# A change to a kernel

A Trainium2 kernel in Tile for eight cores. Each change is traced through the code before it is run; then its result is given, and at the end why.

## The inputs

From the reference program:

~~~python
D_MODEL = 1024
BATCH = 1
SEQ = 512
DEPTH = 1
PLE_DIM = 256
N_ATT_HEADS = 8
ATT_HEAD_DIM = 64
ATT_WIDTH = N_ATT_HEADS * ATT_HEAD_DIM
KV_RANK = 128
N_IDX_HEADS = 8
IDX_HEAD_DIM = 64
TOPK_MAX = 256
Q_BLOCK = 128
D_CONV = 512
CONV_GROUPS = 8
CONV_K = 3
D_FF = 2816
FFN_CONV_K = 3
N_BRANCHES = 2
LN_EPS = 1e-5
DEEPNORM_ALPHA = (2.0 * DEPTH) ** 0.25
DEEPNORM_BETA = (8.0 * DEPTH) ** -0.25
IN_SPLITS = (ATT_WIDTH, KV_RANK, N_IDX_HEADS * IDX_HEAD_DIM, IDX_HEAD_DIM, N_IDX_HEADS,
             D_CONV, D_CONV, D_CONV, D_MODEL, D_MODEL)
IN_WIDTH = sum(IN_SPLITS)
kernel_name = "hybrid_dsa_shortconv_convffn_deepnorm_ple"
~~~

The reference program's inputs, by name, type and shape, before any split over the cores:

~~~text
x: bfloat16 [1, 512, 1024]
p: bfloat16 [1, 1, 512, 256]
ln_emb_g: bfloat16 [1024]
ln_emb_b: bfloat16 [1024]
w_in: bfloat16 [1, 1024, 4808]
b_gate: bfloat16 [1, 2, 1024]
kv_norm_g: bfloat16 [1, 128]
w_uk: bfloat16 [1, 8, 128, 64]
w_uv: bfloat16 [1, 8, 128, 64]
k_idx_ln_g: bfloat16 [1, 64]
k_idx_ln_b: bfloat16 [1, 64]
mix_conv_w: bfloat16 [1, 3, 512]
mix_conv_b: bfloat16 [1, 512]
w_br_att: bfloat16 [1, 512, 1024]
w_br_conv: bfloat16 [1, 512, 1024]
w_o: bfloat16 [1, 1024, 1024]
ln1_g: bfloat16 [1, 1024]
ln1_b: bfloat16 [1, 1024]
w_ffn_up: bfloat16 [1, 1024, 5632]
ffn_conv_w: bfloat16 [1, 3, 5632]
ffn_conv_b: bfloat16 [1, 5632]
w_ffn_down: bfloat16 [1, 2816, 1024]
w_ple_gate: bfloat16 [1, 1024, 1024]
b_ple_gate: bfloat16 [1, 1024]
w_ple: bfloat16 [1, 256, 1024]
ln2_g: bfloat16 [1, 1024]
ln2_b: bfloat16 [1, 1024]
~~~

## The kernel

This version passes the check below. Parts that the changes do not touch are left out, as marked.

~~~python
import numpy as np
import ml_dtypes
from concourse import mybir
import concourse.bass as bass
BF = mybir.dt.bfloat16
F32 = mybir.dt.float32
FH = mybir.dt.float16
ACTF = mybir.ActivationFunctionType
OP = mybir.AluOpType
AX = mybir.AxisListType
D = 1024
ALPHA = 2.0 ** 0.25
EPS = 1e-5
NEG = -1e30
RG = [list(range(8))]
def input_shard_spec():
    tok = ("core_a", "core_b", "hbm")
    return {
        "x": (None, tok, None),
        "p": (None, None, tok, None),
    }
def kernel(tc, ins, outs):
    nc = tc.nc
    out = outs[0]
    pe, act, dve, pool, sp = nc.tensor, nc.scalar, nc.vector, nc.gpsimd, nc.sync
# ... lines 26 to 36 left out
    with tc.sbuf_pool(name="sb", bufs=1) as sb, tc.sbuf_pool(name="wk", bufs=2) as wk, \
            tc.psum_pool(name="ps", bufs=4) as psb, tc.psum_pool(name="pss", bufs=3) as pss, \
            tc.psum_pool(name="pst", bufs=1) as pst:
        def big(name):
            return psb.tile([128, 512], F32, name=name, tag="big")
        def small(name, shape=(128, 512), dt=F32):
            return pss.tile(list(shape), dt, name=name, tag="small")
        def tpt(name, shape, dt=BF):
            return pst.tile(list(shape), dt, name=name, tag="tp")
        def ld(o, i):
            return sp.dma_start(out=o, in_=i)
        H0 = sb.tile([128, 8, 512], FH, name="H0")
        KC = sb.tile([128, 8, 192], FH, name="KC")
        GA = sb.tile([128, 8, 2, 64], BF, name="GA")
        CY = sb.tile([64, 8, 64], BF, name="CY")
        H1 = [sb.tile([128, 8, 256], BF, name=f"H1{j}") for j in range(2)]
        E = [sb.tile([128, 8, 256], BF, name=f"E{j}") for j in range(2)]
        OG = sb.tile([64, 8, D], BF, name="OG")
        with tc.collective(replica_groups=RG,
                           shared_outs=[t[:] for t in (H0, KC, GA, CY, H1[0], H1[1], E[0], E[1], OG)], sems=9) as cc, \
                tc.manual_schedule():
            sems = list(cc.sems)
            def gather(dst, src):
                s = sems.pop(0)
                inc = cc.remote_dma_broadcast_einops(dst[:], src, remote_sem=s, repeat="R p f -> S p R f")
                cc.wait_inc(s, inc, acquire=[dst[:]])
            def a2a(dst, src):
                s = sems.pop(0)
                inc = cc.remote_dma_broadcast_einops(dst, src, remote_sem=s, rearrange="R P S F -> S P R F")
                cc.wait_inc(s, inc, acquire=[dst])
            mhalf = sb.tile([128, 2], F32, name="mhalf")
            dve.memset(mhalf[:], -0.5)
            def rstd(o, i, n, f):
                dve.tensor_scalar(out=i, in0=i, scalar1=EPS, scalar2=None, op0=OP.add)
                pool.tensor_tensor(out=o, in0=i, in1=mhalf[0:n, 0:f], op=OP.pow)
            r8 = lambda v: v.rearrange("(k p) -> k p", p=128)
            x_sb = sb.tile([64, D], BF, name="x_sb")
            ld(x_sb[:], ins["x"][0])
            idf = sb.tile([128, 256], F32, name="idf")
            PR = sb.tile([32, 128], BF, name="PR")
# ... lines 77 to 84 left out
            wkq = sb.tile([128, 8, 712], BF, name="wkq", tag="WA")
            w_in = ins["w_in"][0].rearrange("(k p) c -> p k c", p=128)
            for j in range(4):
                ld(wkq[:, 2 * j:2 * j + 2], w_in[:, 2 * j:2 * j + 2, 512:1224])
            mk_sb = sb.tile([128, 256], BF, name="mk_sb")
            ld(mk_sb[:], c_mk[bass.ds(pid, 1)].rearrange("o p s -> (o p) s"))
            wqa = sb.tile([128, 8, 512], BF, name="wqa", tag="WB")
            for j in range(2):
                ld(wqa[:, 4 * j:4 * j + 4], w_in[:, 4 * j:4 * j + 4, 0:512])
            wz = sb.tile([128, 512], BF, name="wz")
            dve.memset(wz[:], 0.0)
            def keep_warm(n, alloc):
                for _ in range(n):
                    d = alloc("wm")
                    pe.matmul(d[:], wz[:, 0:128], wz[:], start=True, stop=True)
            tpw = lambda name: tpt(name, [128, 512], F32)
            keep_warm(12, big)
            warm = sb.tile([128, 1], F32, name="warm")
            dve.memset(warm[:], 0.0)
            act.activation(out=warm[:], in_=warm[:], func=ACTF.Tanh)
            onec = sb.tile([128, 1], BF, name="onec")
            dve.memset(onec[:], 1.0 / 1024.0)
            oner = sb.tile([1, 64], BF, name="oner")
            dve.memset(oner[:], 1.0)
            DL = sb.tile([65, 2, 64], FH, name="DL")
            dve.memset(DL[64:65, 0, :], 0.0)
            dve.memset(DL[64:65, 1, :], 1.0)
            INF = 3.0e38
            srt = sb.tile([128, 129], F32, name="srt")
            mn = sb.tile([128, 130], F32, name="mn")
            dve.memset(mn[:, 129:130], NEG * 0.1)
            dve.memset(srt[:, 0:1], INF)
            PQ = sb.tile([64, 128], BF, name="PQ")
            dve.memset(PQ[:], 0.0)
            PF = sb.tile([32, 352], BF, name="PF")
            dve.memset(PF[:], 0.0)
            qh = sb.tile([128, 4, 128], FH, name="qh")
            ql = sb.tile([128, 4, 128], FH, name="ql")
            pool.memset(qh[:], 0.0)
            pool.memset(ql[:], 0.0)
            qaT = sb.tile([128, 4, 128], FH, name="qaT")
            pool.memset(qaT[:], 0.0)
            cu = wk.tile([64, 514], F32, name="cu", tag="gu")
            pool.memset(cu[:, 0:2], 0.0)
            ib = sb.tile([128, 128], BF, name="ib")
            idh = sb.tile([128, 128], FH, name="idh")
            I2 = sb.tile([128, 64], BF, name="I2")
            dup = sb.tile([128, 2, 128], BF, name="dup")
            st = sb.tile([64, 2, 6], F32, name="st")
            for j in range(2):
                dve.bn_stats(out=st[:, j, :], in_=x_sb[:, 512 * j:512 * j + 512])
            mv = sb.tile([64, 2], F32, name="mv")
            dve.bn_aggr(out=mv[:], in_=st[:].rearrange("p a b -> p (a b)"))
            rs0 = sb.tile([64, 1], F32, name="rs0")
            rstd(rs0[:], mv[:, 1:2], 64, 1)
            pool.tensor_copy(idh[:], idf[:, 0:128])
            xn = sb.tile([64, D], F32, name="xn", tag="WD")
# ... lines 142 to 153 left out
            PV = sb.tile([128, 32], F32, name="PV")
# ... lines 155 to 159 left out
            h0f = sb.tile([128, 8, 64], F32, name="h0f")
            h0g = sb.tile([128, 8, 64], F32, name="h0g", tag="T1")
            h0T = sb.tile([128, 8, 64], FH, name="h0T")
            h0l = sb.tile([128, 8, 64], FH, name="h0l")
            bcv = lambda V, c0, n=8: V[:, c0:c0 + n].unsqueeze(2).to_broadcast([128, n, 64])
            K4 = (slice(0, 4), slice(4, 8))
            for j in range(2):
                dve.tensor_tensor(out=h0g[:, K4[j]], in0=tpx[:, K4[j]], in1=bcv(PV, 4 * j, 4), op=OP.mult)
            for j in range(2):
                dve.tensor_tensor(out=h0f[:, K4[j]], in0=h0g[:, K4[j]], in1=bcv(PV, 8 + 4 * j, 4), op=OP.add)
                act.copy(h0T[:, K4[j]], h0f[:, K4[j]])
            for j in range(2):
                dve.tensor_tensor(out=h0l[:, K4[j]], in0=h0f[:, K4[j]], in1=h0T[:, K4[j]], op=OP.subtract)
            gather(H0, h0T[:].rearrange("p k t -> p (k t)"))
            hs = (h0T, h0l)
            pk = small("pk", (64, 512))
            for k in range(8):
                pe.matmul(pk[:, 0:128], h0T[:, k, :], wkq[:, k, 0:128], start=(k == 0), stop=(k == 7))
            for j in range(16):
                pe.matmul(pk[:, 128:192], hs[j // 8][:, j % 8, :], wkq[:, j % 8, 640:704], start=(j == 0), stop=(j == 15))
            mvv = sb.tile([64, 3], F32, name="mvv")
            sqj = sb.tile([64, 128], BF, name="sqj")
            act.activation(out=sqj[:], in_=pk[:, 0:128], func=ACTF.Square, scale=128.0 ** -0.5, accum_out=mvv[:, 2:3])
            st2 = sb.tile([64, 6], F32, name="st2")
            dve.bn_stats(out=st2[:], in_=pk[:, 128:192])
            dve.bn_aggr(out=mvv[:, 0:2], in_=st2[:])
            rs2 = sb.tile([64, 2], F32, name="rs2")
            rstd(rs2[:], mvv[:, 1:3], 64, 2)
            pw = small("pw", (128, 8))
            for h in range(2):
                for j in range(16):
                    pe.matmul(pw[64 * h:64 * h + 64, :], hs[j // 8][:, j % 8, :], wkq[:, j % 8, 704:712],
                              start=(j == 0), stop=(j == 15))
            pq = small("pq", (128, 4, 64))
            def qidx(t):
                for j in range(16):
                    pe.matmul(pq[:, t, :], wkq[:, j % 8, 128 + 128 * t:256 + 128 * t], hs[j // 8][:, j % 8, :],
                              start=(j == 0), stop=(j == 15))
            qidx(0)
            qidx(1)
            kn = sb.tile([64, 2, 64], F32, name="kn")
            dve.tensor_scalar(out=kn[:], in0=pk[:, 128:192].unsqueeze(1).to_broadcast([64, 2, 64]),
                              scalar1=mvv[:, 0:1], scalar2=rs2[:, 0:1], op0=OP.subtract, op1=OP.mult)
            cn = sb.tile([64, 128], FH, name="cn")
            act.activation(out=cn[:], in_=pk[:, 0:128], func=ACTF.Copy, scale=rs2[:, 1:2])
            tpk = big("tpk")
            pe.transpose(tpk[:, 0:64], kn[:].rearrange("p a b -> p (a b)"), idf[0:64, 0:64])
            tpc = tpt("tpc", [128, 64], FH)
            pe.transpose(tpc[:], cn[:], idh[0:64, 0:64])
            kc = sb.tile([128, 3, 64], FH, name="kc")
            kf = sb.tile([128, 64], F32, name="kf")
            dve.tensor_scalar(out=kf[:], in0=tpk[:, 0:64], scalar1=col(17), scalar2=col(18), op0=OP.mult, op1=OP.add)
            dve.tensor_copy(kc[:, 0, :], kf[:])
            act.copy(kc[:, 2, :], tpc[:])
            klast = dve.tensor_tensor(out=kc[:, 1, :], in0=kf[:], in1=kc[:, 0, :], op=OP.subtract)
            gather(KC, kc[:].rearrange("p a t -> p (a t)"))
            kTs = (KC[:, :, 0:64], KC[:, :, 64:128])
            cTa = KC[:, :, 128:192]
            qidx(2)
            qidx(3)
            held = [klast]
            def ldh(o, i):
                d = sp.dma_start(out=o, in_=i)
                if held:
                    tc.add_manual_dep(d.ins, held.pop().ins.name,
                                      mybir.DependencyInfo(mybir.DependencyClass.Sync, mybir.DependencyReason.DATA),
                                      reason="exchange first")
            wgt = sb.tile([128, 2, 8, 128], BF, name="wgt")
            wcv = sb.tile([128, 3, 8, 64], BF, name="wcv")
            wuk = sb.tile([128, 8, 64], BF, name="wuk")
            wuv = sb.tile([128, 8, 64], BF, name="wuv")
# ... lines 231 to 242 left out
            p_sb = sb.tile([64, 256], BF, name="p_sb")
            ld(p_sb[:], ins["p"][0, 0])
            wpl = sb.tile([128, 2, D], BF, name="wpl")
            ld(wpl[:], ins["w_ple"][0].rearrange("(k p) c -> p k c", p=128))
            wbc = sb.tile([64, 8, D], BF, name="wbc", tag="WC")
# ... lines 248 to 250 left out
            wba = sb.tile([128, 4, D], BF, name="wba", tag="WD")
# ... lines 252 to 254 left out
            wo = sb.tile([128, 8, D], BF, name="wo")
# ... lines 256 to 258 left out
            wsel = sb.tile([128, 4], F32, name="wsel")
            wsc = float(8 ** -0.5 * 64 ** -0.5)
            pwv = pw[:].rearrange("p (a b) -> p a b", b=2)
            dve.tensor_scalar(out=wsel[0:64, :], in0=pwv[0:64, :, 0], scalar1=wsc, scalar2=None, op0=OP.mult)
            dve.tensor_scalar(out=wsel[64:128, :], in0=pwv[64:128, :, 1], scalar1=wsc, scalar2=None, op0=OP.mult)
            Df = sb.tile([128, 4, 64], F32, name="Df")
            Dh = sb.tile([128, 4, 64], BF, name="Dh")
            Dl = sb.tile([128, 4, 64], FH, name="Dl")
            pool.tensor_tensor(out=Df[:], in0=I2[:].unsqueeze(1).to_broadcast([128, 4, 64]),
                               in1=wsel[:].unsqueeze(2).to_broadcast([128, 4, 64]), op=OP.mult)
            pool.tensor_copy(Dh[:], Df[:])
            pool.tensor_tensor(out=Dl[:], in0=Df[:], in1=Dh[:], op=OP.subtract)
            for h in range(2):
                a, z = 64 * h, 64 * h + 64
                act.copy(qh[a:z, :, a:z], pq[a:z])
                dve.tensor_tensor(out=ql[a:z, :, a:z], in0=pq[a:z], in1=qh[a:z, :, a:z], op=OP.subtract)
            rh = sb.tile([128, 4, 512], BF, name="rh", tag="T5")
            rw = sb.tile([128, 4, 512], FH, name="rw", tag="T6")
            psc = small("psc", (128, 256))
            def raw(t):
                pr = big("pr")
                pe.matmul(pr[:], qh[:, t, :], kTs[0], start=True, stop=False)
                pe.matmul(pr[:], qh[:, t, :], kTs[1], start=False, stop=False)
                pe.matmul(pr[:], ql[:, t, :], kTs[0], start=False, stop=True)
                act.activation(out=rh[:, t, :], in_=pr[:], func=ACTF.Relu)
                dve.scalar_tensor_tensor(out=rw[:, t, :], in0=pr[:], scalar=0.0, in1=rh[:, t, :], op0=OP.max, op1=OP.subtract)
            def hsum(t, lo):
                for h in range(2):
                    o = psc[64 * h:64 * h + 64, :]
                    c = slice(256 * h, 256 * h + 256)
                    if lo:
                        pe.matmul(o, Dh[:, t, :], rw[:, t, c], start=False, stop=(t == 3))
                    else:
                        pe.matmul(o, Dh[:, t, :], rh[:, t, c], start=False, stop=False)
                        pe.matmul(o, Dl[:, t, :], rh[:, t, c], start=False, stop=False)
            for h in range(2):
                pe.matmul(psc[64 * h:64 * h + 64, :], ib[:, 64 * h:64 * h + 64], mk_sb[:], start=True, stop=False)
            for t in range(4):
                raw(t)
            for t in range(4):
                hsum(t, 0)
# ... lines 300 to 302 left out
            sc = sb.tile([128, 256], F32, name="sc")
            act.copy(sc[:], psc[:])
            cur = psc
            for r in range(16):
                dve.max(out=srt[:, 1 + 8 * r:9 + 8 * r], in_=cur[:])
                if r < 15:
                    nxt = wk.tile([128, 256], F32, name="nxt")
                    dve.match_replace(out=nxt[:], in_to_replace=srt[:, 1 + 8 * r:9 + 8 * r], in_values=cur[:], imm_value=-INF)
                    cur = nxt
            pqa = small("pqa", (128, 4, 64))
            for t in range(4):
                for k in range(8):
# ... lines 315 to 317 left out
            PW = sb.tile([128, 64], F32, name="PW")
            PC = sb.tile([128, 3, 32], F32, name="PC")
# ... lines 320 to 322 left out
            hb = sb.tile([128, 2], F32, name="hb")
            act.activation(out=hb[:], in_=PW[:, 40:42], func=ACTF.Copy, scale=0.5)
            gsc = sb.tile([128, 1], F32, name="gsc")
            act.activation(out=gsc[:], in_=col(16), func=ACTF.Copy, scale=0.125)
            cvs = []
            for j in (1, 2, 0):
# ... lines 329 to 331 left out
                cv = wk.tile([64, 512], F32, name=f"cv{j}", tag=("ua0", "ua1", "sg")[j])
# ... lines 333 to 335 left out
            wukT = sb.tile([128, 4, 128], BF, name="wukT")
# ... lines 337 to 344 left out
            qlT = sb.tile([128, 512], FH, name="qlT")
            act.activation(out=qlT[:], in_=pql[:].rearrange("p h q -> p (h q)"), func=ACTF.Copy, scale=gsc[:])
            ca = wk.tile([64, 512], F32, name="ca", tag="ua0")
            act.activation(out=ca[:], in_=cu[:, 2:514], func=ACTF.Identity, scale=PW[0:64, 44:45], bias=PW[0:64, 45:46])
            cb = wk.tile([64, 512], F32, name="cb", tag="ua1")
            act.activation(out=cb[:], in_=cu[:, 1:513], func=ACTF.Copy, scale=PW[0:64, 43:44])
            cd = wk.tile([64, 512], F32, name="cd", tag="sg")
# ... lines 352 to 354 left out
            cy = sb.tile([64, 512], BF, name="cy")
# ... lines 356 to 358 left out
            GL = [sb.tile([65, D], BF, name=f"GL{j}") for j in range(2)]
# ... lines 360 to 362 left out
            bpg = sb.tile([1, D], BF, name="bpg")
            ld(bpg[:], ins["b_ple_gate"][:])
            wup = sb.tile([128, 2, 8, 352], BF, name="wup", tag="WA")
# ... lines 366 to 370 left out
            wdn = sb.tile([128, 3, D], BF, name="wdn", tag="WB")
# ... lines 372 to 374 left out
            wpg = sb.tile([128, 8, D], BF, name="wpg", tag="WC")
# ... lines 376 to 381 left out
            pTs = sb.tile([128, 2, 64], BF, name="pTs")
# ... lines 383 to 392 left out
            gs = sb.tile([128, 8, 2, 64], BF, name="gs")
            for j in range(2):
# ... lines 395 to 397 left out
                gt = wk.tile([128, 512], BF, name="gt")
                act.activation(out=gt[:], in_=pg[:], func=ACTF.Tanh, scale=0.5, bias=hb[:, j:j + 1])
                pool.tensor_scalar(out=gs[:, :, j, :], in0=gt[:].rearrange("p (s t) -> p s t", s=8),
                                   scalar1=0.5, scalar2=0.5, op0=OP.mult, op1=OP.add)
            a2a(GA[:].rearrange("p r j t -> p r (j t)"), gs[:].rearrange("p s j t -> p s (j t)"))
            cN = sb.tile([128, 4, 128], FH, name="cN")
            tp = small("tpcn", (128, 4, 128), FH)
            for r in range(8):
                pe.transpose(tp[64 * (r % 2):64 * (r % 2) + 64, r // 2, :], KC[:, r, 128:192], idh[:])
            act.copy(cN[:], tp[:])
            pls = []
            for t in range(4):
                pl = big("pl")
                pe.matmul(pl[:], qlT[:, 128 * t:128 * t + 128], cTa, start=True, stop=False)
                pls.append(pl)
            pR = small("pR", (128, 128))
            pe.matmul(pR[:], idf[:, 128:256], srt[:, 128:0:-1], start=True, stop=True)
            keep_warm(5, tpw)
            dve.tensor_copy(mn[:, 128:129], srt[:, 128:129])
            dve.tensor_tensor(out=mn[:, 0:128], in0=srt[:, 0:128], in1=pR[:], op=OP.min)
            thr = sb.tile([128, 1], F32, name="thr")
            dve.tensor_reduce(out=thr[:], in_=mn[:], axis=AX.X, op=OP.max)
            mb = sb.tile([128, 256], BF, name="mb")
            dve.tensor_scalar(out=mb[:], in0=sc[:], scalar1=thr[:], scalar2=NEG, op0=OP.is_lt, op1=OP.mult)
            PT = sb.tile([128, 4, 512], FH, name="PT", tag="T5")
            po = small("po")
            olT = sb.tile([128, 8, 64], BF, name="olT")
            pat = small("pat", (128, 4, 64))
            atT = sb.tile([128, 4, 64], BF, name="atT")
            nms, exs, sms, dgs = [], [], [], []
            def att_max(t):
                for h in range(2):
                    pe.matmul(pls[t][:, 256 * h:256 * h + 256], dup[:, h, :], mb[:], start=False, stop=(h == 1))
                nm = sb.tile([128, 1], F32, name=f"nm{t}")
                dve.tensor_reduce(out=nm[:], in_=pls[t][:], axis=AX.X, op=OP.max, negate=True)
                ex = sb.tile([128, 512], FH, name=f"ex{t}")
                sm = sb.tile([128, 1], F32, name=f"sm{t}")
                act.activation(out=ex[:], in_=pls[t][:], func=ACTF.Exp, bias=nm[:], accum_out=sm[:])
                exs.append(ex)
                sms.append(sm)
            def att_recip(t):
                ri = sb.tile([128, 1], F32, name=f"ri{t}")
                dve.reciprocal(out=ri[:], in_=sms[t][:])
                dg = sb.tile([128, 128], FH, name=f"dg{t}")
                dve.tensor_scalar(out=dg[:], in0=ib[:], scalar1=ri[:], scalar2=None, op0=OP.mult)
                dgs.append(dg)
            def att_pp(t, eng):
                pp = big("pp")
                for c in range(4):
                    pe.matmul(pp[:, 128 * c:128 * c + 128], exs[t][:, 128 * c:128 * c + 128], dgs[t][:], start=True, stop=True)
                if eng is act:
                    act.copy(PT[:, t, :], pp[:])
                else:
                    dve.tensor_copy(PT[:, t, :], pp[:])
            def att_out(t):
                for c in range(4):
                    pe.matmul(po[:, 128 * t:128 * t + 128], cN[:, c, :], PT[:, t, 128 * c:128 * c + 128],
                              start=(c == 0), stop=(c == 3))
            def att_val(t):
                o = olT[:, 2 * t:2 * t + 2, :].rearrange("p h q -> p (h q)")
                if t % 2 == 0:
                    act.activation(out=o, in_=po[:, 128 * t:128 * t + 128], func=ACTF.Copy, scale=col(16))
                else:
                    dve.tensor_scalar(out=o, in0=po[:, 128 * t:128 * t + 128], scalar1=col(16), scalar2=None, op0=OP.mult)
                for h in (2 * t, 2 * t + 1):
                    q0 = 64 * (h % 2)
                    pe.matmul(pat[q0:q0 + 64, t, :], wuv[:, h, :], olT[:, h, :], start=True, stop=True)
            pbc = small("pbc", (128, 8, 64))
            def pbc_mm(ms):
                for m in ms:
                    for r in range(8):
                        pe.matmul(pbc[:, m, :], wbc[:, r, 128 * m:128 * m + 128], CY[:, r, :], start=(r == 0), stop=(r == 7))
            for t in range(4):
                att_max(t)
                if t == 2:
                    att_recip(0)
            ppl = tpt("ppl", [128, 8, 64], F32)
            for m in range(8):
                for k in range(2):
                    pe.matmul(ppl[:, m, :], wpl[:, k, 128 * m:128 * m + 128], pTs[:, k, :], start=(k == 0), stop=(k == 1))
            pbc_mm(range(2))
            keep_warm(1, big)
            att_pp(0, dve)
            att_recip(1)
            att_pp(1, act)
            pbc_mm(range(2, 4))
            att_recip(2)
            att_pp(2, dve)
            att_out(0)
            att_recip(3)
            att_pp(3, act)
            att_out(1)
            pbc_mm(range(4, 6))
            att_val(0)
            att_out(2)
            att_val(1)
            pbc_mm(range(6, 8))
            att_out(3)
            att_val(2)
            act.copy(atT[:, 0:2], pat[:, 0:2])
            att_val(3)
            plv = sb.tile([128, 8, 64], F32, name="plv")
            act.activation(out=plv[:], in_=ppl[:], func=ACTF.Copy, scale=0.5)
            gcs = sb.tile([128, 8, 64], F32, name="gcs", tag="T3")
            act.copy(gcs[:], pbc[:])
            gcv = sb.tile([128, 8, 64], F32, name="gcv", tag="T4")
            pool.tensor_tensor(out=gcv[:], in0=gcs[:], in1=GA[:, :, 1, :], op=OP.mult)
            pba = small("pba", (128, 8, 64))
            for m in range(8):
                for k in range(2):
                    pe.matmul(pba[:, m, :], wba[:, k, 128 * m:128 * m + 128], atT[:, k, :], start=(m + k == 0), stop=False)
            dve.tensor_copy(atT[:, 2:4], pat[:, 2:4])
            for m in range(8):
                for k in range(2, 4):
                    pe.matmul(pba[:, m, :], wba[:, k, 128 * m:128 * m + 128], atT[:, k, :], start=False, stop=(m == 7 and k == 3))
            mg1 = sb.tile([128, 8, 64], F32, name="mg1", tag="T1")
            mgT = sb.tile([128, 8, 64], BF, name="mgT")
            pwo = small("pwo", (128, 8, 64))
            for j in range(2):
                dve.tensor_tensor(out=mg1[:, K4[j]], in0=pba[:, K4[j]], in1=GA[:, K4[j], 0, :], op=OP.mult)
                dve.tensor_tensor(out=mgT[:, K4[j]], in0=mg1[:, K4[j]], in1=gcv[:, K4[j]], op=OP.add)
                if j == 0:
                    keep_warm(2, big)
                for m in range(8):
                    for k in range(4 * j, 4 * j + 4):
                        pe.matmul(pwo[:, m, :], wo[:, k, 128 * m:128 * m + 128], mgT[:, k, :], start=(m + k == 0), stop=(m == 7 and k == 7))
            class LN:
                def __init__(self, name, gl):
                    self.n, self.gl = name, gl
                    self.y = sb.tile([128, 8, 64], F32, name=name + "y", tag="T2")
                    self.yb = sb.tile([128, 8, 64], BF, name=name + "yb", tag="LNb")
                    self.ysq = sb.tile([128, 8, 64], BF, name=name + "sq", tag="LNs")
                    self.pm = tpt(name + "pm", [64, 2], F32)
                def stats(self, j):
                    s = K4[j]
                    dve.tensor_copy(self.yb[:, s], self.y[:, s])
                    act.activation(out=self.ysq[:, s], in_=self.y[:, s], func=ACTF.Square)
                def stats_mm(self):
                    keep_warm(3, big)
                    for q, t in ((0, self.yb), (1, self.ysq)):
                        for k in range(8):
                            pe.matmul(self.pm[:, q:q + 1], t[:, k, :], onec[:], start=(k == 0), stop=(k == 7))
                def coef(self):
                    n, pm = self.n, self.pm
                    s = pm
                    m2 = sb.tile([64, 1], F32, name=n + "m2")
                    act.activation(out=m2[:], in_=s[:, 0:1], func=ACTF.Square)
                    v = sb.tile([64, 1], F32, name=n + "v")
                    dve.scalar_tensor_tensor(out=v[:], in0=s[:, 1:2], scalar=EPS, in1=m2[:], op0=OP.add, op1=OP.subtract)
                    rm = sb.tile([64, 2], F32, name=n + "rm")
                    dve.tensor_scalar(out=v[:], in0=v[:], scalar1=EPS, scalar2=None, op0=OP.max)
                    pool.tensor_tensor(out=rm[:, 0:1], in0=v[:], in1=mhalf[0:64, 0:1], op=OP.pow)
                    dve.scalar_tensor_tensor(out=rm[:, 1:2], in0=s[:, 0:1], scalar=-1.0, in1=rm[:, 0:1], op0=OP.mult, op1=OP.mult)
                    dve.tensor_tensor(out=DL[0:64, :, :], in0=ib[0:64, 0:64].unsqueeze(1).to_broadcast([64, 2, 64]),
                                      in1=rm[:].unsqueeze(2).to_broadcast([64, 2, 64]), op=OP.mult)
                    self.ab = []
                    keep_warm(5, big)
                    for j in range(2):
                        ab = big(n + "ab")
                        for k in range(4):
                            c = 512 * j + 128 * k
                            pe.matmul(ab[:, 128 * k:128 * k + 128], self.gl[:, c:c + 128],
                                      DL[:].rearrange("p a t -> p (a t)"), start=True, stop=True)
                        self.ab.append(ab[:].rearrange("p (k a t) -> p k a t", k=4, a=2))
                    self.z = sb.tile([128, 8, 64], F32, name=n + "z", tag="T3")
                def mul(self, j):
                    dve.tensor_tensor(out=self.z[:, K4[j]], in0=self.y[:, K4[j]], in1=self.ab[j][:, :, 0, :], op=OP.mult)
                def add(self, j, o):
                    dve.tensor_tensor(out=o[:, K4[j]], in0=self.z[:, K4[j]], in1=self.ab[j][:, :, 1, :], op=OP.add)
            l1 = LN("l1", GL[0])
            for j in range(2):
                dve.scalar_tensor_tensor(out=l1.y[:, K4[j]], in0=h0f[:, K4[j]], scalar=ALPHA, in1=pwo[:, K4[j]], op0=OP.mult, op1=OP.add)
            for j in range(2):
                l1.stats(j)
            l1.stats_mm()
            l1.coef()
            h1T = sb.tile([128, 8, 64], BF, name="h1T")
            h1f = sb.tile([128, 8, 64], F32, name="h1f")
            l1.mul(0)
            l1.mul(1)
            for j in range(2):
                l1.add(j, h1T)
                gather(H1[j], h1T[:, K4[j]].rearrange("p k t -> p (k t)"))
            for j in range(2):
                l1.add(j, h1f)
            ppg = small("ppg", (128, 8, 64))
            for m in range(8):
                pe.matmul(ppg[:, m, :], bpg[:, 128 * m:128 * m + 128], oner[:], start=True, stop=False)
                for k in range(8):
                    pe.matmul(ppg[:, m, :], wpg[:, k, 128 * m:128 * m + 128], h1T[:, k, :], start=False, stop=(k == 7))
            pgt = sb.tile([128, 8, 64], F32, name="pgt", tag="T4")
            act.activation(out=pgt[:], in_=ppg[:], func=ACTF.Tanh, scale=0.5)
            dve.scalar_tensor_tensor(out=plv[:], in0=pgt[:], scalar=1.0, in1=plv[:], op0=OP.add, op1=OP.mult)
            res = sb.tile([128, 8, 64], F32, name="res")
            dve.scalar_tensor_tensor(out=res[:], in0=h1f[:], scalar=ALPHA, in1=plv[:], op0=OP.mult, op1=OP.add)
            fT = sb.tile([128, 3, 512], BF, name="fT", tag="T6")
            W3 = (128, 128, 96)
            pus, uas = {}, {}
            def up_mm(i, h, ks):
                w = W3[i]
                if (i, h) not in pus:
                    pus[i, h] = big("pu")
                for k in ks:
                    pe.matmul(pus[i, h][0:w, :], wup[:, h, k, 128 * i:128 * i + w],
                              H1[k // 4][:, :, 64 * (k % 4):64 * (k % 4) + 64], start=(k == 0), stop=(k == 7))
            def up_evac(i, h):
                w, r, pu = W3[i], 4 * h, pus[i, h]
                ua = wk.tile([128, 512], F32, name=f"ua{h}")
                act.activation(out=ua[0:w, :], in_=pu[0:w, :], func=ACTF.Identity, scale=PC[0:w, i, r + 2:r + 3], bias=PC[0:w, i, r + 3:r + 4])
                uas[i, h] = ua
            def up_tap(i, h, d):
                w, r, pu, ua = W3[i], 4 * h + 2 - d, pus[i, h], uas[i, h]
                dve.scalar_tensor_tensor(out=ua[0:w, d:512], in0=pu[0:w, 0:512 - d], scalar=PC[0:w, i, r:r + 1],
                                         in1=ua[0:w, d:512], op0=OP.mult, op1=OP.add)
            def up_act(i):
                w = W3[i]
                sg = wk.tile([128, 512], F32, name="sg")
                act.activation(out=sg[0:w, :], in_=uas[i, 0][0:w, :], func=ACTF.Tanh, scale=0.5)
                gu = wk.tile([128, 512], F32, name="gu")
                pool.tensor_tensor(out=gu[0:w, :], in0=uas[i, 0][0:w, :], in1=sg[0:w, :], op=OP.mult)
                pool.tensor_tensor(out=gu[0:w, :], in0=gu[0:w, :], in1=uas[i, 0][0:w, :], op=OP.add)
                return gu
            def up_fin(i, gu):
                w = W3[i]
                dve.tensor_tensor(out=fT[0:w, i, :], in0=gu[0:w, :], in1=uas[i, 1][0:w, :], op=OP.mult)
            up_mm(0, 0, range(4))
            up_mm(0, 1, range(4))
            gus = []
            for i in range(3):
                up_mm(i, 0, range(4, 8) if i == 0 else range(8))
                up_evac(i, 0)
                up_tap(i, 0, 1)
                up_tap(i, 0, 2)
                if i:
                    up_fin(i - 1, gus[i - 1])
                up_mm(i, 1, range(4, 8) if i == 0 else range(8))
                if i < 2:
                    up_evac(i, 1)
                gus.append(up_act(i))
                if i == 2:
                    up_evac(i, 1)
                up_tap(i, 1, 1)
                up_tap(i, 1, 2)
            up_fin(2, gus[2])
            D2a = sb.tile([128, 2, 8, 4, 64], BF, name="D2a", tag="WD")
            pds = {}
            def down_mm(m, iis):
                if m not in pds:
                    pds[m] = big("pd") if m in (0, 1, 5, 6) else small("pd")
                for i in iis:
                    w = W3[i]
                    pe.matmul(pds[m][:], wdn[0:w, i, 128 * m:128 * m + 128], fT[0:w, i, :], start=(i == 0), stop=(i == 2))
            def down_ev(m):
                o = D2a[:, m // 4, :, m % 4, :]
                src = pds[m][:].rearrange("p (s t) -> p s t", s=8)
                if m % 2 == 0:
                    act.copy(o, src)
                else:
                    dve.tensor_copy(o, src)
            for m in range(5):
                down_mm(m, (0, 1))
            for m in range(4):
                down_mm(m, (2,))
                down_ev(m)
            a2a(E[0][:], D2a[:, 0].rearrange("p s m t -> p s (m t)"))
            for m in range(4, 8):
                down_mm(m, range(3) if m > 4 else (2,))
                down_ev(m)
            a2a(E[1][:], D2a[:, 1].rearrange("p s m t -> p s (m t)"))
            l2 = LN("l2", GL[1])
            for j in range(2):
                pf = small("pf", (128, 4, 64))
                if j == 0:
                    keep_warm(6, big)
                for r in range(8):
                    pe.matmul(pf[:].rearrange("p m t -> p (m t)"), ib[:], E[j][:, r, :], start=(r == 0), stop=(r == 7))
                dve.tensor_tensor(out=l2.y[:, K4[j]], in0=res[:, K4[j]], in1=pf[:], op=OP.add)
                l2.stats(j)
            l2.stats_mm()
            l2.coef()
            oT = sb.tile([128, 8, 64], BF, name="oT")
            l2.mul(0)
            l2.mul(1)
            tps = [tpt("tpo", [64, 4, 128]), small("tpo1", (64, 4, 128), BF)]
            orow = sb.tile([64, D], BF, name="orow", tag="T4")
            for j in range(2):
                l2.add(j, oT)
                for k in range(4 * j, 4 * j + 4):
                    pe.transpose(tps[j][:, k - 4 * j, :], oT[:, k, :], ib[:])
            act.copy(orow[:, 0:512], tps[0][:].rearrange("p k c -> p (k c)"))
            dve.tensor_copy(orow[:, 512:1024], tps[1][:].rearrange("p k c -> p (k c)"))
            gather(OG, orow[:])
            sp.dma_start(out=out[0].rearrange("(r q) c -> q r c", q=64), in_=OG[:])
~~~

## The check

Each version is built for the chip and then run in the instruction-level simulator with its race detector on. The run must end, and the outputs must be finite and agree with the reference within bounds. A version can fail by a data race, a semaphore race, a deadlock, NaN or inf, wrong values, a read of memory that it has not written, or a refusal by the build. The simulator fills memory that was never written with NaN and refuses most reads of bytes that still belong to an earlier tile. Tile gives a tile its slot at its first write; tiles of one tag take their slots in the order in which the code first writes them, while other ready work may be reordered; a deadlock over slots is found when the kernel is built.

## Change 1, to the kernel above

~~~diff
--- before.py
+++ after.py
@@ -51,9 +51,9 @@
         CY = sb.tile([64, 8, 64], BF, name="CY")
         H1 = [sb.tile([128, 8, 256], BF, name=f"H1{j}") for j in range(2)]
         E = [sb.tile([128, 8, 256], BF, name=f"E{j}") for j in range(2)]
-        OG = sb.tile([64, 8, D], BF, name="OG")
+        OG = [sb.tile([64, 8, 512], BF, name=f"OG{j}") for j in range(2)]
         with tc.collective(replica_groups=RG,
-                           shared_outs=[t[:] for t in (H0, KC, GA, CY, H1[0], H1[1], E[0], E[1], OG)], sems=9) as cc, \
+                           shared_outs=[t[:] for t in (H0, KC, GA, CY, H1[0], H1[1], E[0], E[1], OG[0], OG[1])], sems=10) as cc, \
                 tc.manual_schedule():
             sems = list(cc.sems)
             def gather(dst, src):
@@ -94,11 +94,11 @@
             wz = sb.tile([128, 512], BF, name="wz")
             dve.memset(wz[:], 0.0)
             def keep_warm(n, alloc):
+                d = alloc("wm")
                 for _ in range(n):
-                    d = alloc("wm")
                     pe.matmul(d[:], wz[:, 0:128], wz[:], start=True, stop=True)
             tpw = lambda name: tpt(name, [128, 512], F32)
-            keep_warm(12, big)
+            keep_warm(11, big)
             warm = sb.tile([128, 1], F32, name="warm")
             dve.memset(warm[:], 0.0)
             act.activation(out=warm[:], in_=warm[:], func=ACTF.Tanh)
@@ -173,13 +173,14 @@
             gather(H0, h0T[:].rearrange("p k t -> p (k t)"))
             hs = (h0T, h0l)
             pk = small("pk", (64, 512))
+            pkc = big("pkc")
             for k in range(8):
-                pe.matmul(pk[:, 0:128], h0T[:, k, :], wkq[:, k, 0:128], start=(k == 0), stop=(k == 7))
+                pe.matmul(pkc[0:64, 0:128], h0T[:, k, :], wkq[:, k, 0:128], start=(k == 0), stop=(k == 7))
             for j in range(16):
                 pe.matmul(pk[:, 128:192], hs[j // 8][:, j % 8, :], wkq[:, j % 8, 640:704], start=(j == 0), stop=(j == 15))
             mvv = sb.tile([64, 3], F32, name="mvv")
             sqj = sb.tile([64, 128], BF, name="sqj")
-            act.activation(out=sqj[:], in_=pk[:, 0:128], func=ACTF.Square, scale=128.0 ** -0.5, accum_out=mvv[:, 2:3])
+            act.activation(out=sqj[:], in_=pkc[0:64, 0:128], func=ACTF.Square, scale=128.0 ** -0.5, accum_out=mvv[:, 2:3])
             st2 = sb.tile([64, 6], F32, name="st2")
             dve.bn_stats(out=st2[:], in_=pk[:, 128:192])
             dve.bn_aggr(out=mvv[:, 0:2], in_=st2[:])
@@ -201,7 +202,7 @@
             dve.tensor_scalar(out=kn[:], in0=pk[:, 128:192].unsqueeze(1).to_broadcast([64, 2, 64]),
                               scalar1=mvv[:, 0:1], scalar2=rs2[:, 0:1], op0=OP.subtract, op1=OP.mult)
             cn = sb.tile([64, 128], FH, name="cn")
-            act.activation(out=cn[:], in_=pk[:, 0:128], func=ACTF.Copy, scale=rs2[:, 1:2])
+            act.activation(out=cn[:], in_=pkc[0:64, 0:128], func=ACTF.Copy, scale=rs2[:, 1:2])
             tpk = big("tpk")
             pe.transpose(tpk[:, 0:64], kn[:].rearrange("p a b -> p (a b)"), idf[0:64, 0:64])
             tpc = tpt("tpc", [128, 64], FH)
@@ -271,6 +272,8 @@
             for h in range(2):
                 a, z = 64 * h, 64 * h + 64
                 act.copy(qh[a:z, :, a:z], pq[a:z])
+            for h in range(2):
+                a, z = 64 * h, 64 * h + 64
                 dve.tensor_tensor(out=ql[a:z, :, a:z], in0=pq[a:z], in1=qh[a:z, :, a:z], op=OP.subtract)
             rh = sb.tile([128, 4, 512], BF, name="rh", tag="T5")
             rw = sb.tile([128, 4, 512], FH, name="rw", tag="T6")
@@ -293,6 +296,7 @@
                         pe.matmul(o, Dl[:, t, :], rh[:, t, c], start=False, stop=False)
             for h in range(2):
                 pe.matmul(psc[64 * h:64 * h + 64, :], ib[:, 64 * h:64 * h + 64], mk_sb[:], start=True, stop=False)
+            keep_warm(4, big)
             for t in range(4):
                 raw(t)
             for t in range(4):
@@ -412,7 +416,7 @@
                 pls.append(pl)
             pR = small("pR", (128, 128))
             pe.matmul(pR[:], idf[:, 128:256], srt[:, 128:0:-1], start=True, stop=True)
-            keep_warm(5, tpw)
+            keep_warm(4, tpw)
             dve.tensor_copy(mn[:, 128:129], srt[:, 128:129])
             dve.tensor_tensor(out=mn[:, 0:128], in0=srt[:, 0:128], in1=pR[:], op=OP.min)
             thr = sb.tile([128, 1], F32, name="thr")
@@ -471,37 +475,26 @@
                 att_max(t)
                 if t == 2:
                     att_recip(0)
-            ppl = tpt("ppl", [128, 8, 64], F32)
-            for m in range(8):
-                for k in range(2):
-                    pe.matmul(ppl[:, m, :], wpl[:, k, 128 * m:128 * m + 128], pTs[:, k, :], start=(k == 0), stop=(k == 1))
-            pbc_mm(range(2))
-            keep_warm(1, big)
+            att_recip(1)
+            pbc_mm(range(5))
             att_pp(0, dve)
-            att_recip(1)
+            pbc_mm(range(5, 8))
+            att_recip(2)
             att_pp(1, act)
-            pbc_mm(range(2, 4))
-            att_recip(2)
-            att_pp(2, dve)
+            att_recip(3)
+            att_pp(2, act)
             att_out(0)
-            att_recip(3)
-            att_pp(3, act)
+            att_pp(3, dve)
             att_out(1)
-            pbc_mm(range(4, 6))
             att_val(0)
+            keep_warm(1, tpw)
             att_out(2)
             att_val(1)
-            pbc_mm(range(6, 8))
+            keep_warm(1, tpw)
             att_out(3)
+            act.copy(atT[:, 0:2], pat[:, 0:2])
             att_val(2)
-            act.copy(atT[:, 0:2], pat[:, 0:2])
             att_val(3)
-            plv = sb.tile([128, 8, 64], F32, name="plv")
-            act.activation(out=plv[:], in_=ppl[:], func=ACTF.Copy, scale=0.5)
-            gcs = sb.tile([128, 8, 64], F32, name="gcs", tag="T3")
-            act.copy(gcs[:], pbc[:])
-            gcv = sb.tile([128, 8, 64], F32, name="gcv", tag="T4")
-            pool.tensor_tensor(out=gcv[:], in0=gcs[:], in1=GA[:, :, 1, :], op=OP.mult)
             pba = small("pba", (128, 8, 64))
             for m in range(8):
                 for k in range(2):
@@ -510,6 +503,10 @@
             for m in range(8):
                 for k in range(2, 4):
                     pe.matmul(pba[:, m, :], wba[:, k, 128 * m:128 * m + 128], atT[:, k, :], start=False, stop=(m == 7 and k == 3))
+            gcs = sb.tile([128, 8, 64], F32, name="gcs", tag="T3")
+            act.copy(gcs[:], pbc[:])
+            gcv = sb.tile([128, 8, 64], F32, name="gcv", tag="T4")
+            pool.tensor_tensor(out=gcv[:], in0=gcs[:], in1=GA[:, :, 1, :], op=OP.mult)
             mg1 = sb.tile([128, 8, 64], F32, name="mg1", tag="T1")
             mgT = sb.tile([128, 8, 64], BF, name="mgT")
             pwo = small("pwo", (128, 8, 64))
@@ -537,7 +534,7 @@
                     for q, t in ((0, self.yb), (1, self.ysq)):
                         for k in range(8):
                             pe.matmul(self.pm[:, q:q + 1], t[:, k, :], onec[:], start=(k == 0), stop=(k == 7))
-                def coef(self):
+                def coef(self, warm):
                     n, pm = self.n, self.pm
                     s = pm
                     m2 = sb.tile([64, 1], F32, name=n + "m2")
@@ -551,7 +548,7 @@
                     dve.tensor_tensor(out=DL[0:64, :, :], in0=ib[0:64, 0:64].unsqueeze(1).to_broadcast([64, 2, 64]),
                                       in1=rm[:].unsqueeze(2).to_broadcast([64, 2, 64]), op=OP.mult)
                     self.ab = []
-                    keep_warm(5, big)
+                    keep_warm(warm, big)
                     for j in range(2):
                         ab = big(n + "ab")
                         for k in range(4):
@@ -570,7 +567,14 @@
             for j in range(2):
                 l1.stats(j)
             l1.stats_mm()
-            l1.coef()
+            ppl = small("ppl", (128, 8, 64))
+            for m in range(8):
+                for k in range(2):
+                    pe.matmul(ppl[:, m, :], wpl[:, k, 128 * m:128 * m + 128], pTs[:, k, :], start=(k == 0), stop=(k == 1))
+            plv = sb.tile([128, 8, 64], F32, name="plv")
+            act.activation(out=plv[:], in_=ppl[:], func=ACTF.Copy, scale=0.5)
+            l1.coef(4)
+            keep_warm(3, tpw)
             h1T = sb.tile([128, 8, 64], BF, name="h1T")
             h1f = sb.tile([128, 8, 64], F32, name="h1f")
             l1.mul(0)
@@ -609,41 +613,37 @@
                 w, r, pu, ua = W3[i], 4 * h + 2 - d, pus[i, h], uas[i, h]
                 dve.scalar_tensor_tensor(out=ua[0:w, d:512], in0=pu[0:w, 0:512 - d], scalar=PC[0:w, i, r:r + 1],
                                          in1=ua[0:w, d:512], op0=OP.mult, op1=OP.add)
-            def up_act(i):
+            def up_gate(i):
                 w = W3[i]
                 sg = wk.tile([128, 512], F32, name="sg")
                 act.activation(out=sg[0:w, :], in_=uas[i, 0][0:w, :], func=ACTF.Tanh, scale=0.5)
                 gu = wk.tile([128, 512], F32, name="gu")
-                pool.tensor_tensor(out=gu[0:w, :], in0=uas[i, 0][0:w, :], in1=sg[0:w, :], op=OP.mult)
-                pool.tensor_tensor(out=gu[0:w, :], in0=gu[0:w, :], in1=uas[i, 0][0:w, :], op=OP.add)
+                if i < 2:
+                    pool.tensor_tensor(out=gu[0:w, :], in0=uas[i, 0][0:w, :], in1=sg[0:w, :], op=OP.mult)
+                    pool.tensor_tensor(out=gu[0:w, :], in0=gu[0:w, :], in1=uas[i, 0][0:w, :], op=OP.add)
+                else:
+                    dve.scalar_tensor_tensor(out=gu[0:w, :], in0=sg[0:w, :], scalar=1.0, in1=uas[i, 0][0:w, :],
+                                             op0=OP.add, op1=OP.mult)
                 return gu
             def up_fin(i, gu):
                 w = W3[i]
                 dve.tensor_tensor(out=fT[0:w, i, :], in0=gu[0:w, :], in1=uas[i, 1][0:w, :], op=OP.mult)
-            up_mm(0, 0, range(4))
-            up_mm(0, 1, range(4))
             gus = []
             for i in range(3):
-                up_mm(i, 0, range(4, 8) if i == 0 else range(8))
-                up_evac(i, 0)
-                up_tap(i, 0, 1)
-                up_tap(i, 0, 2)
-                if i:
-                    up_fin(i - 1, gus[i - 1])
-                up_mm(i, 1, range(4, 8) if i == 0 else range(8))
-                if i < 2:
-                    up_evac(i, 1)
-                gus.append(up_act(i))
-                if i == 2:
-                    up_evac(i, 1)
-                up_tap(i, 1, 1)
-                up_tap(i, 1, 2)
+                for h in range(2):
+                    up_mm(i, h, range(8))
+                    up_evac(i, h)
+                    up_tap(i, h, 1)
+                    up_tap(i, h, 2)
+                    if i and not h:
+                        up_fin(i - 1, gus[i - 1])
+                gus.append(up_gate(i))
             up_fin(2, gus[2])
             D2a = sb.tile([128, 2, 8, 4, 64], BF, name="D2a", tag="WD")
             pds = {}
             def down_mm(m, iis):
                 if m not in pds:
-                    pds[m] = big("pd") if m in (0, 1, 5, 6) else small("pd")
+                    pds[m] = (big, big, small, small, small, tpw, big, big)[m]("pd")
                 for i in iis:
                     w = W3[i]
                     pe.matmul(pds[m][:], wdn[0:w, i, 128 * m:128 * m + 128], fT[0:w, i, :], start=(i == 0), stop=(i == 2))
@@ -654,14 +654,14 @@
                     act.copy(o, src)
                 else:
                     dve.tensor_copy(o, src)
-            for m in range(5):
+            for m in range(7):
                 down_mm(m, (0, 1))
             for m in range(4):
                 down_mm(m, (2,))
                 down_ev(m)
             a2a(E[0][:], D2a[:, 0].rearrange("p s m t -> p s (m t)"))
             for m in range(4, 8):
-                down_mm(m, range(3) if m > 4 else (2,))
+                down_mm(m, range(3) if m > 6 else (2,))
                 down_ev(m)
             a2a(E[1][:], D2a[:, 1].rearrange("p s m t -> p s (m t)"))
             l2 = LN("l2", GL[1])
@@ -674,17 +674,19 @@
                 dve.tensor_tensor(out=l2.y[:, K4[j]], in0=res[:, K4[j]], in1=pf[:], op=OP.add)
                 l2.stats(j)
             l2.stats_mm()
-            l2.coef()
+            l2.coef(7)
+            keep_warm(3, tpw)
             oT = sb.tile([128, 8, 64], BF, name="oT")
             l2.mul(0)
             l2.mul(1)
             tps = [tpt("tpo", [64, 4, 128]), small("tpo1", (64, 4, 128), BF)]
             orow = sb.tile([64, D], BF, name="orow", tag="T4")
+            ov = out[0].rearrange("(r q) c -> q r c", q=64)
             for j in range(2):
                 l2.add(j, oT)
+                c = slice(512 * j, 512 * j + 512)
                 for k in range(4 * j, 4 * j + 4):
                     pe.transpose(tps[j][:, k - 4 * j, :], oT[:, k, :], ib[:])
-            act.copy(orow[:, 0:512], tps[0][:].rearrange("p k c -> p (k c)"))
-            dve.tensor_copy(orow[:, 512:1024], tps[1][:].rearrange("p k c -> p (k c)"))
-            gather(OG, orow[:])
-            sp.dma_start(out=out[0].rearrange("(r q) c -> q r c", q=64), in_=OG[:])
+                act.copy(orow[:, c], tps[j][:].rearrange("p k c -> p (k c)"))
+                gather(OG[j], orow[:, c])
+                sp.dma_start(out=ov[:, :, c], in_=OG[j][:])
~~~

### Trace

1. The hunks, in order.
- OG becomes OG[0], OG[1], each [64, 8, 512] BF; `shared_outs` gains an entry and `sems` goes 9 to 10.
- `keep_warm` takes one tile per call; the first call runs 11 matmuls instead of 12.
- New `pkc` (tag big) holds pk's columns 0:128, with both ACT readers redirected.
- The qh copies and ql subtractions become two loops.
- `keep_warm(4, big)` is added before `raw`; `keep_warm(5, tpw)` becomes 4.
- The attention tail is reordered; `ppl`/`plv` leave it, `gcs`/`gcv` go after pba.
- `coef(warm)` takes a count; `ppl` is now tag small, after `l1.stats_mm()`; `keep_warm(3, tpw)` follows coef.
- The up loop is reordered, with gate 2 on DVE.
- Down: pd5 goes to tag tp, pd6 and pd7 to big; the early loop covers 7.
- Output: each half is copied, gathered and stored separately.

2. Semaphores. `sems.pop(0)` runs once per gather or a2a. Printed calls are H0, KC, GA, H1 twice, E twice and OG: 8. CY's call is in a left-out part, making 9, which matches the old `sems=9`. With OG[0] and OG[1] there are 10, matching `sems=10`. Each transfer has its own semaphore, so no wait can be met by another transfer's increments.

3. OG space and shapes. Old: 8*1024*2 = 16,384 bytes per partition. New: 2 * 8*512*2 = 16,384. Source `orow[:, c]` is [64, 512], and the destination is [64, 8, 512] under "R p f -> S p R f", the form already used for H1 halves. Names OG0 and OG1 are distinct, so the bufs=1 pool gives them separate slots.

4. `keep_warm` with one tile. Does repeated writing of one bank race? Every write comes from PE with the same full-array position and `start=True`; the Trainium skill states that matmuls start and complete in program order. Nobody reads the tile. It can be released after its last matmul, so no slot is held.

5. `pkc`. It is [128, 512] F32, one bank; matmuls write `pkc[0:64, 0:128]` with k=0 starting and k=7 stopping. Square and the later Copy read exactly that region. pk now has only 128:192 written, and bn_stats and kn read only 128:192, so no unwritten column is consumed. Big slots: pkc lives until cn, tpk takes another of four. The small order remains pk, pw, pq, and the reads of pk that release it do not depend on a later small tile.

6. qh/ql. ACT copies h=0 and h=1 of pq, then DVE reads pq and qh. Every ql read has its qh written by the preceding loop. Both engines read one bank, a collision risk by the skill's PSUM page; Tile orders same-bank accesses of two engines. Both DVE operands start at partition a, so the starts agree.

7. The warm tile before `raw`. It takes one big slot, is released by PE alone, then pr tiles rotate. psc is in a small bank, so its open groups keep their has_written bits.

8. Attention order. dgs is appended by recip 0 (inside the loop at t=2), then 1, 2, 3. att_pp(0) comes after recip 1, att_pp(1) after recip 2, att_pp(2) and att_pp(3) after recip 3: each index exists. The four pls fill all four big slots; pp0 waits for an Exp to release one, and those Exps precede on ACT without needing pp. att_out(0) reads PT[:, 0], att_out(1) reads PT[:, 1], att_out(2) PT[:, 2] and att_out(3) PT[:, 3], all written earlier in the text.

9. Do the three small slots close a cycle? First writes run pbc, po, pat, then pba. pbc is now still held at pba, because gcs follows it, and pat is held until `atT[:, 2:4]`, which also follows pba's first half. That leaves po. Its last reader is att_val(3)'s DVE `tensor_scalar`, before pba and independent of it. So pba gets po's slot. Before pwo, both pat (DVE copy) and pbc (ACT gcs) are released without needing pwo. No cycle forms.

10. `act.copy(atT[:, 0:2], pat[:, 0:2])` now precedes att_val(2). Columns t=0 and t=1 are written by att_val(0) and att_val(1), both earlier. att_val(2)'s matmuls write the same bank with start=True; Tile orders them after the ACT read, and that read needs only att_val(1). The data in t=0,1 is untouched by a bit clear.

11. gcs/gcv. ACT reads the complete pbc (m 0..4, then 5..7). gcv is still written by Pool before mgT's read. Tags T3 and T4 keep their first-write order: gcs then l1.z then l2.z, gcv then pgt then orow. The a2a wait for GA stays ahead.

12. tp slot (one buffer). Sequence: wm tiles in attention, l1.pm (first written in stats_mm), wm after coef, pd5, l2.pm, wm, tpo. Does wm after coef wait on itself? pm's last read is rm[:, 1:2] on DVE, before the DL write that the earlier ab matmuls already need. pd5 is freed by down_ev(5) before l2.pm. Every predecessor ends independently.

13. ppl as small. At that point pba and pwo have been read out by mg1 and l1.y, and pat and pbc are gone. Eight m-groups finish one after another, so a bank-wide clear at each start harms nothing: only bits clear, data stays. plv is written before its first read, the `scalar_tensor_tensor` after pgt. wpl and pTs have untagged-over buffers of their own.

14. Up loop. First trip: pu(0,0), evac, taps 1 and 2; pu(0,1), evac, taps; gate 0. Middle i=1: h=0 taps, then up_fin(0) with gu0 and uas[0,1], both made in trip 0. Last i=2: ua0 needs trip 0's ua0 released (Pool gate 0); ua1 needs up_fin(0), passed in trip 1. gu2 needs gu0 released, likewise. Gate 2: (sg+1)*ua equals ua*sg+ua, in SBUF with both inputs at partition 0, w=96. All 8 k are accumulated in a single call.

15. Down slots. Big: pd0, pd1, pd6, pd7 = 4; small: pd2, 3, 4 = 3; tp: pd5. That fits exactly once the pu tiles and ppg drain, and their readers never wait for pd. For m=4,5,6 the late call supplies only i=2; m=7 runs all three. Each bank starts at i=0 and stops at i=2. pf then reuses small slots already evacuated by pd2 and pd3.

16. Output halves. For j=0 ACT writes orow[:, 0:512], gather sends it, and SP stores OG[0] after the acquire; j=1 uses disjoint columns of orow and of `ov[:, :, c]`. Could SP blocked on half 0 stall peers' half 1? Half 0 depends only on every core's half 0, issued first everywhere in the same text, so the chain is acyclic. Reading orow by the transfer while ACT writes the other half touches different bytes. tps[1] is small, after both pf tiles were consumed by l2.y.

17. Weighing. No step led to a fault. The riskiest change is pba's slot with pbc held; it closes on att_val(3)'s read of po preceding pba. Next is the tp sharing by pd5, closed by `down_ev(5)`. What the left-out lines hold in tags big and small cannot be checked. The forecast is a pass.

Verdict before the run: it passes the check (chance of passing: 88 in 100).

### Result

The version passed the check.

## Why change 1 passed

A near version deadlocked:

~~~text
concourse.bass_interp.DeadlockException: Deadlock detected!
Tile ppl_1056 (needed by I-1057, InstMatmult from kernel.py::573) is waiting for a slot of tag 'tp' of pool 'pst' (bufs=1); all of that tag's slots are held by l1pm_1029.
If the tiles on a line above must be live at the same time, raise bufs= for their tag or give some of them another tag.
Core 0, ins I-1058, InstMatmult from kernel.py::573 deadlocked waiting for instruction I-1057, InstMatmult from kernel.py::573 to start in instruction I-1058
Core 0, ins I-1059, InstMatmult from kernel.py::573 deadlocked waiting for instruction I-1058, InstMatmult from kernel.py::573 to start in instruction I-1059
[cut]
~~~

From that version to this one:

~~~diff
--- before.py
+++ after.py
@@ -568,5 +568,5 @@
                 l1.stats(j)
             l1.stats_mm()
-            ppl = tpt("ppl", [128, 8, 64], F32)
+            ppl = small("ppl", (128, 8, 64))
             for m in range(8):
                 for k in range(2):
~~~

Most at risk is the moved `ppl`, which stands between `l1.stats_mm()` and `l1.coef(4)`. There `l1.pm` has been written and `coef` has not yet read it. Tag tp of pool `pst` has `bufs=1`, and `ppl = small("ppl", (128, 8, 64))` keeps `ppl` off that slot. In tag small, `po`, `pat`, `pbc`, `pba` and `pwo` have readers placed before `ppl`: the `olT` and `atT` evacuations, `gcs`, `mg1` and `l1.y`. None needs `ppl`.

The near version had `tpt("ppl", ...)`. Its message says `ppl_1056`, needed by I-1057, waits for the slot held by `l1pm_1029`, and I-1058 waits for I-1057. The tail is cut; the rest of the cycle is likely this. ACT is in order under `manual_schedule`, and the `plv` activation reads `ppl` ahead of `coef`'s Square, a reader of `pm`. So `pm` is released after `plv`, `plv` needs `ppl`, and `ppl` needs `pm`'s slot. PE closes nothing by itself, since `pm`'s readers need no later matmul.

The deciding rule, that a slot is freed only after every access to its tile, is Tile's; the message shows the slot still held by `l1pm_1029`. The Trainium skill gives ACT's strict FIFO. Earlier `ppl` could use tp because it was written and read before `l1.pm` was first written.

On a chip. No chip run of this version is shown, and a pass in the simulator leaves that open.

The trace in hindsight. The forecast was right. One detail of step 1 proves false: `pd6` does not go to big, because the old line already put 0, 1, 5 and 6 there. Nothing rests on it, since step 15 counts `pd6` in big. Step 13 decided the place where the near version broke: it lists `pat`, `pbc`, `pba` and `pwo` as already read, so tag small has a slot for `ppl`; step 12 rightly lists tp's users without `ppl`. Neither step follows ACT's order of `plv` before Square, which is the likely reason that tp failed, and step 17 ranks `pba` and `pd5` as riskier. Recounts agree: 8 printed transfers plus CY under the old 9, 10 now, 16,384 bytes either way for OG, and 4 big, 3 small and 1 tp tile in the down stage. Step 2 relied on CY's left-out call, and step 17 left open the left-out big and small tiles; the pass settles both for the checker.

To carry over. When a PSUM tile moves between another tile's write and its reads, check that the two do not share a one-slot tag, and whether the moved tile's reader sits ahead of the holder's reader on an in-order engine.
